# A change to a kernel

A Trainium2 kernel in raw Bass. Each change is traced through the code before it is run; then its result is given, and at the end why.

## The inputs

From the reference program:

~~~python
D_MODEL = 1024
BATCH = 1
SEQ = 512
DEPTH = 2
HEAD_DIM = 64
ROPE_DIM = HEAD_DIM // 4
ROPE_THETA = 500000.0
Q_BLOCK = 128
LN_EPS = 1e-5
DIFF_HEADS = 4
NSA_HEADS = 8
NSA_KV_HEADS = 2
NSA_CMP_LEN = 32
NSA_CMP_STRIDE = 16
NSA_CMP_HIDDEN = 256
NSA_SEL_LEN = 64
NSA_TOPK = 8
NSA_WINDOW = 512
NSA_Q_BLOCK = 64
NSA_N_BRANCH = 3
NSA_BIG = 1e4
NEG = -1e30
FOX_HEADS = D_MODEL // HEAD_DIM
FOX_WIDTH = FOX_HEADS * HEAD_DIM
D_FF = 4 * D_MODEL
ALPHA = (2 * DEPTH) ** 0.25
BETA = (8 * DEPTH) ** -0.25
N_EVEN = (DEPTH + 1) // 2
N_ODD = DEPTH // 2
DIFF_QK = DIFF_HEADS * 2 * HEAD_DIM
DIFF_V = DIFF_HEADS * 2 * HEAD_DIM
NSA_Q = NSA_HEADS * HEAD_DIM
NSA_KV = NSA_KV_HEADS * HEAD_DIM
EVEN_SPLITS = (DIFF_QK, DIFF_QK, DIFF_V, NSA_Q, NSA_KV, NSA_KV, NSA_KV, NSA_KV, NSA_KV, NSA_KV, NSA_HEADS * NSA_N_BRANCH)
EVEN_COLS = sum(EVEN_SPLITS)
EVEN_MIX = DIFF_V + NSA_Q
ODD_SPLITS = (FOX_WIDTH, FOX_WIDTH, FOX_WIDTH, FOX_HEADS)
ODD_COLS = sum(ODD_SPLITS)
DEPTH_2 = 1
def setup_inputs(seed=0):
    out = dict(first_inputs(seed))
    for name, value in second_inputs(seed + 1).items():
        if name != "x":
            out[name + "_2"] = value
    return out
def setup_inputs(seed=0):
    import zlib
    import numpy as np
    out = dict(_drawn_inputs(seed))
    spreads = {}
    factors = {'diff_subln': 23.651,
     'nsa_pe': 30.325,
     'nsa_cmp_b1': 56.516,
     'ctx_2': 8.0,
     'c_ctx_2': 8.0,
     'b_ada_2': 4.245,
     'ssd_conv_b_2': 8.0,
     'ssd_dt_bias_2': 3.251,
     'ssd_d_2': 35.161,
     'ssd_norm_w_2': 4.602,
     'pool_scale_2': 8.0,
     'ln1_b_2': 2.776,
     'ffn_conv_b_2': 8.0,
     'ln2_b_2': 2.852,
     'nsa_cmp_w1': 2.95}
    for name, (base, spread) in spreads.items():
        noise = np.random.default_rng([zlib.crc32(name.encode()), seed]).standard_normal(out[name].shape)
        drawn = base * np.exp(spread * noise) if base else spread * noise
        out[name] = __import__('jax').numpy.asarray(drawn.astype(out[name].dtype))
    for name, factor in factors.items():
        out[name] = (out[name] * factor).astype(out[name].dtype)
    return out
~~~

## The kernel

This version passes the check below. Parts that the changes do not touch are left out, as marked.

~~~python
import math
from contextlib import ExitStack
import numpy as np
import concourse.bass as bass
from concourse import mybir
F32 = mybir.dt.float32
F32R = mybir.dt.float32r
ALU = mybir.AluOpType
ACT = mybir.ActivationFunctionType
AX = mybir.AxisListType
P = 128
D = 1024
S = 512
TT = S // P
KT = D // P
# ... lines 16 to 33 left out
def shape_constants():
    half = 8
# ... lines 36 to 94 left out
        self.total, self.base, self.before, self.own = {}, {}, {}, {}
    def add(self, stage, **counts):
        self.before[stage] = dict(self.total)
        for what, n in counts.items():
            self.base[stage, what] = self.total.get(what, 0)
            self.own[stage, what] = n
            self.total[what] = self.total.get(what, 0) + n
# ... lines 102 to 105 left out
def build(nc, A, out, debug=None):
    where = A["where"]
    st = Stages()
    st.add("proj0", quarters=24, act=24)
# ... lines 110 to 123 stand in the diff
    st.add("out2", quarters=8, dve=8, ln=40, std=8, norm=4)
    st.add("x5", tr=8)
    st.add("ffn2", quarters=88, act=44, hidden=22, dve=8, ln=28, std=4)
# ... lines 127 to 131 left out
    MLPS = ("mlp0", "mlp1")
# ... lines 133 to 150 left out
    for stage, order in LN_ORDER.items():
        assert len(order) == {"out2": 40, "mlp1": 52, "ln_ctx": 12}.get(stage, 28)
    NORMS = ("out0", "mlp0", "out1", "mlp1", "out2", "ffn2")
    UPS, UNITS = 32, 16
    NORMAL = {"mlp0": 8, "mlp1": 10}
    LINEAR = [("U", c) for c in range(6)]
# ... lines 157 to 166 left out
    AT = {x: n for n, x in enumerate(LINEAR)}
# ... lines 168 to 170 left out
    for kind, u in SPLITS[FIRST_SUM:]:
        STAGED += [(kind, u)] if kind != "C" else []
        STAGED += [("C", u - 6)] if kind == "S" and u >= 6 else [("C", u + 8)] if kind == "C" and 2 <= u < 8 else []
    MLP_STAGED, MLP_ENDS = len(STAGED), 4
    C_ROWS = (1, 2, 0, 3)
    HELD_IN = {"mlp0": {8: (0, 1), 9: (4, 3), 10: (8, 5), 11: (None, 4), 12: (None, 5), 13: (None, 6), 14: (12, 7), 15: (None, 7)},
               "mlp1": {10: (4, 3), 11: (8, 5), 12: (None, 6), 13: (None, 7), 14: (None, 8), 15: (None, 9)}}
    LAST_PASS = {"mlp0": (13, 11, 12, 15, 8, 9, 10, 14), "mlp1": (12, 14, 15, 13, 10, 11)}
    ADA_SUM_BEHIND = {6: 0, 9: 1, 12: 2, 15: 3, 19: 4, 22: 5, 25: 6, 28: 7}
    ADA_TURN_BEHIND = {17: 0, 30: 1}
# ... lines 181 to 187 stand in the diff
        step = [c for c, (j, ks) in ADA_STEPS.items() if j == job and k in ks][0]
        ADA_LOAD_BEHIND.setdefault(min(step + 4, UPS - 1), []).append(load)
    FFN = ffn_order()
    UP_AT = {m: n for n, (kind, m) in enumerate(FFN) if kind == "up"}
    DVE_LOWS = FFN.index(("down1", 2))
    DOWN_AT = {(kind, k): n for n, (kind, k) in enumerate(FFN) if kind != "up"}
    SPLIT0, TILE0, at, tiles_at = {}, {}, 0, 0
    for stage, n, n_tiles in (("proj0", 24, 6), ("out0", 8, 6), ("mlp0", MLP_QUARTERS, 0), ("proj1", 28, 6), ("out1", 8, 6), ("mlp1", MLP_QUARTERS, 0), ("w_in", 20, 3), ("out2", 8, 6),
# ... lines 196 to 212 left out
    with ctx:
# ... lines 214 to 217 left out
        def sem(name):
            return ctx.enter_context(nc.semaphore(name))
# ... lines 220 to 231 left out
        XT = sb("XT", [P, KT, S])
        ring = sb("ring", [P, 2, 4096])
# ... lines 234 to 251 left out
        scratch = wide[:, 26:28, :].rearrange("p a b -> p (a b)")
# ... lines 253 to 278 left out
        G = [pb(f"G{i}") for i in range(4)]
        TR = [pb(f"TR{i}") for i in range(2)]
        OB = [pb(f"OB{i}") for i in range(2)]
# ... lines 282 to 291 left out
        x_in = [sem(f"x_tile_{t}_in") for t in range(TT)]
        xt_in = [sem(f"x_features_{n}_in") for n in range(4)]
# ... lines 294 to 297 left out
        quarters = sem("slab_quarters_used")
        act_out = sem("psum_emptied_by_scalar")
        dve_out = sem("psum_emptied_by_vector")
# ... lines 301 to 314 left out
        w_lo = sem("weight_low_parts")
        xt_hi = sem("xt_high_parts")
        up_in = [sem(f"up_weights_{n}_in") for n in range(4)]
# ... lines 318 to 324 stand in the diff
        raw_sums = sem("down_weight_sums")
        hid_sums = sem("hidden_block_sums")
        staged_h = sem("hidden_block_high_parts")
        staged_l = sem("hidden_block_low_parts")
# ... lines 329 to 417 left out
        def high_split(act, stage, n, first=False):
# ... lines 419 to 421 left out
            elif stage in MLPS:
                act.wait_ge(up_in[n], 16 * ((15 if n < 2 else 1) * MLPS.index(stage) + 1))
# ... lines 424 to 431 left out
            nc.scalar.activation(quarter_part(weights(stage, n)[0], stage, n), quarter_part(raw_quarter(stage, n), stage, n), ACT.Copy).then_inc(w_hi, 1)
        def low_split(eng, tt_, stage, n):
            Q = SPLIT0[stage] + n
            eng.wait_ge(w_hi, Q + 1)
            wh, wl = weights(stage, n)
            tt_(out=quarter_part(wl, stage, n), in0=quarter_part(raw_quarter(stage, n), stage, n), in1=quarter_part(wh, stage, n), op=ALU.subtract).then_inc(w_lo, 1)
        def turn_bank(t, h, stage=None):
# ... lines 439 to 444 left out
        def tile_wait(eng, stage, n0, slab_, t):
            if t < TT - 1:
                eng.wait_ge(tile_done, TILE0[stage] + (TT - 1) * slab_ + t + 1)
            else:
                eng.wait_ge(quarters, st(stage, "quarters") + n0 + 4)
        def n_quarters(stage):
            return len(FFN)
        def hid(c):
            return wide[:, c, :]
# ... lines 454 to 457 left out
        def quarters_in(eng, stage, n):
            eng.wait_ge(quarters, st(stage, "quarters") + n)
# ... lines 460 to 476 left out
        def staged_at(stage, x, u):
            return MLPS.index(stage) * MLP_STAGED + STAGED.index((x, u)) + 1
        def block_high(act, stage, x, u):
# ... lines 480 to 484 left out
            elif x == "B":
                act.wait_ge(hid_sums, 4 * (UNITS * i + u + 1))
                quarters_in(act, stage, AT["U", UPS - 1] + 1 if u < 3 else AT["D", UNITS - 1] + 1 if u == 3 else AT["B", u - 4] + 1)
                src, dst = both(wide, u, 256), pair_of(staged_pair(x, u)[0])
            elif x == "S":
                act.wait_ge(hid_sums, 4 * (UNITS * i + u + 1))
                quarters_in(act, stage, AT["U", UPS - 1] + 1 if u < 4 else AT["S", u - 4] + 1)
                src, dst = unit(u)[:, 0, :], staged_pair(x, u)[0]
            else:
                act.wait_ge(hid_last, UNITS * i + u + 1)
                act.wait_ge(staged_l, staged_at(stage, "S", u))
                src, dst = unit(u)[:, 1:3, :], unit_r(u)[:, 0::3, :]
            nc.scalar.activation(dst, src, ACT.Copy).then_inc(staged_h, 1)
        def block_low(dve, stage, x, u):
            dve.wait_ge(staged_h, staged_at(stage, x, u))
# ... lines 500 to 505 left out
            nc.vector.tensor_tensor(out=lo, in0=src, in1=hi, op=ALU.subtract).then_inc(staged_l, 1)
# ... lines 507 to 510 left out
        def down_count(stage, u):
            i = MLPS.index(stage)
            return 16 * (i + 1 if u == 14 else 8 * i + 8 if u == 15 else (7 if u % 2 else 8) * i + u // 2 + 1)
        def mlp_raw(kind, u):
            if kind == "U":
                r = u if u < 4 else u % 2
                return ring[:, 1, r * 1024:(r + 1) * 1024]
            if kind == "D":
                return raw_down(u)[:, 0:1024]
# ... lines 520 to 526 stand in the diff
            i = MLPS.index(stage)
            if kind == "U":
                eng.wait_ge(up_in[u % 2], 16 * (15 * i + u // 2))
            elif kind == "D":
                eng.wait_ge(down_in[down_slot(u)], down_count(stage, u))
# ... lines 532 to 538 stand in the diff
            if kind == "S":
                r = 0 if u == UNITS - 1 else 3
                return [x[:, r, 512 * (u % 2):512 * (u % 2) + 512] for x in (Wh, Wl)]
            if kind == "C" and u >= NORMAL[stage]:
# ... lines 543 to 546 left out
            else:
                r = C_ROWS[u % 4] if kind == "C" else u % 3 if kind == "B" else 3 if (kind, u) == ("D", 15) else AT[kind, u] % 4
# ... lines 549 to 559 left out
        def mlp_high(act, stage, kind, u):
            mlp_landed(act, stage, kind, u)
            quarters_in(act, stage, weights_free(stage, kind, u))
            nc.scalar.activation(mlp_weights(stage, kind, u)[0], mlp_raw(kind, u), ACT.Copy).then_inc(w_hi, 1)
        def mlp_low(dve, stage, kind, u):
            dve.wait_ge(w_hi, SPLIT0[stage] + SPLIT_AT[kind, u] + 1)
            wh, wl = mlp_weights(stage, kind, u)
            nc.vector.tensor_tensor(out=wl, in0=mlp_raw(kind, u), in1=wh, op=ALU.subtract).then_inc(w_lo, 1)
        P1B, P2B = (TR[0], TR[1]), (OB[0], OB[1])
        P7B, P5B, P6B = (G[0], G[1]), (G[2], G[3]), P2B
# ... lines 570 to 624 left out
        def context_bank(n):
            bank, half = ((0, 0), (0, 1), (1, 0), (1, 1), (0, 0), (1, 0), (2, 0))[n]
# ... lines 627 to 717 left out
        def stage_high(act, n):
# ... lines 719 to 722 left out
            for x, src in ((0, QT), (2, KTT)):
                nc.scalar.activation(staged(n)[:, x, :], src[:, n, :], ACT.Copy).then_inc(staged_hi, 1)
        def fox_scalar(act):
# ... lines 726 to 733 left out
            def scale(n):
                act.wait_ge(pair_rec, 4 * n + 4)
                for e in range(2):
                    p = pair_scores(n, e, 3)
                    nc.scalar.activation(p, p, ACT.Copy, scale=rsp[:, n % 2, 3, e:e + 1]).then_inc(pair_scaled_act, 1)
            def mixed_high(n):
# ... lines 740 to 742 left out
                nc.scalar.activation(mixed(n)[0], OB[n % 2][:, :], ACT.Copy).then_inc(mix_hi, 1)
# ... lines 744 to 1172 left out
        def even_gpsimd(gp):
# ... lines 1174 to 1186 left out
            def normed_low(i):
                gp.wait_ge(even_normed_hi, i + 1)
                hi, lo = mixed(i)
                tt(out=lo, in0=wide[:, 8 + i, :], in1=hi, op=ALU.subtract).then_inc(even_normed_lo, 1)
# ... lines 1191 to 1298 left out
        def modulated_low(eng, tt_, stage, t, halves=(0, 1)):
            for h in halves:
                eng.wait_ge(xt_hi, X_HIGH[stage] + high_place(stage, t, h))
                x = [y[:, 4 * h:4 * h + 4, t * P:(t + 1) * P] for y in (XTl, XTh)]
                tt_(out=x[0], in0=modulated(stage, t, h).rearrange("p (b c) -> p b c", b=4), in1=x[1], op=ALU.subtract).then_inc(tr_out, 1)
# ... lines 1304 to 1312 left out
        def gpsimd_second(gp, gain_bias):
            tt = nc.gpsimd.tensor_tensor
            for h in range(2):
                b = slice(4 * h, 4 * h + 4)
                gp.wait_ge(s_twoa, A2.of(f"cth{h}"))
                gp.wait_ge(quarters, st("mlp1", "quarters") + AT["C", 9] + 1)
# ... lines 1319 to 1383 left out
            def low_hidden(p):
                if 0 <= p < 22:
                    gp.wait_ge(hid_hi, h0 + p + 1)
                    y = SUMS[2 * (p % 2)].rearrange("p (a n) -> p a n", a=2)
                    tt(out=hidden_both(HALF[1], p), in0=y, in1=hidden_both(HALF[0], p), op=ALU.subtract).then_inc(hidden, 1)
# ... lines 1389 to 1399 left out
        def tensor_second(pe, stage_start, slab_wait, token_slab, token_slab_by_tile, normalized, first_quarters):
            mm_, tr_ = nc.tensor.matmul, nc.tensor.transpose
            Q0, q0, v = SPLIT0["w_in"], st("w_in", "quarters"), st("mlp1", "dve")
# ... lines 1403 to 1408 left out
            def main_product(n, c=slice(0, S)):
                w = halves_of(n)
# ... lines 1411 to 1422 stand in the diff
            main_product(1, slice(0, 2 * P))
            for n in (2, 3):
# ... lines 1425 to 1528 left out
            def chunk_states(c, x, *free):
                pe.wait_ge(s_two, V2.of(f"xm{c}{x}"))
                for eng, name in free:
                    pe.wait_ge(*((s_two, V2.of(name)) if eng == "V" else (s_twoa, A2.of(name))))
# ... lines 1533 to 1927 left out
        def vector_second(dve, down_wait, layer_norm, first_half):
# ... lines 1929 to 2109 left out
            def gated_residual(x, ps, g, at, alpha=ALPHA_2):
                dve.wait_ge(dve_out, at + (st("out2", "dve") - 1))
                tt(out=ogf, in0=ps, in1=g, op=ALU.mult).then_inc(res_steps, 1)
                dve.wait_ge(res_steps, at)
                stt(out=x, in0=x, scalar=alpha, in1=ogf, op0=ALU.mult, op1=ALU.add).then_inc(dve_out, 1)
# ... lines 2115 to 2120 left out
            def modulated_second(t):
# ... lines 2122 to 2131 left out
                tt(out=lo, in0=y, in1=hi, op=ALU.subtract).then_inc(tr_out, 1)
# ... lines 2133 to 2168 left out
        def _(sp):
            def features(n):
                sp.dma_start(x_raw[:, 2 * n:2 * n + 2, :], A["x_features"][:, 2 * n:2 * n + 2, :]).then_inc(xt_in[n], 16)
            def raw_chunks(first, last, ahead):
                with sp.Fori(0, (last - first) // 2) as i:
                    for s in range(2):
                        sp.wait_ge(w_lo, i * 4 + (2 * first + 2 * s - 2 + ahead))
                        sp.wait_ge(xt_in[0], 16)
                        sp.dma_start(ring[:, 1, s * 2048:(s + 1) * 2048], A["chunks"][bass.ds(i * 2 + (first + s), 1), :, :].rearrange("o p c -> p (o c)")).then_inc(raw_in[s], 16)
            def raw_chunk(c):
                sp.dma_start(ring[:, 1, (c % 2) * 2048:(c % 2 + 1) * 2048], A["chunks"][c]).then_inc(raw_in[c % 2], 16)
            def mlp_loads(stage, start):
                i, Q, q = MLPS.index(stage), SPLIT0[stage], st(stage, "quarters")
                scratch = A["down_sums"][i]
                def up(c):
                    sp.dma_start(mlp_raw("U", c), A["ups"][i, c]).then_inc(up_in[c if c < 4 else c % 2], 16)
# ... lines 2185 to 2193 left out
                def down(u):
                    if u == 0:
                        sp.wait_ge(w_lo, Q + 4)
                    elif u == 1:
                        sp.wait_ge(ln_dve, LN_PLACE[NORMS[NORMS.index(stage) - 1], "bi", TT - 1])
# ... lines 2199 to 2205 left out
                def low_made(x):
                    sp.wait_ge(w_lo, Q + SPLIT_AT[x] + 1)
                def first_sums(u):
                    if u < 2:
                        low_made(("U", UPS - 2 + u))
                    elif u == 2:
                        sp.wait_ge(quarters, q + AT["U", UPS - 1] + 1)
                    else:
                        low_made(("B", u - 3))
                    sp.wait_ge(sums_stored[down_slot(u)], down_count(stage, u))
                    sp.dma_start(mlp_raw("B", u), scratch[u, :, 1024:2048]).then_inc(first_sums_in[u % 3], 16)
                def sixth_sums(u):
# ... lines 2218 to 2230 stand in the diff
                        low_made(("C", u - 8))
                    x = mlp_raw("C", u)
                    sp.dma_start(x[:, 0:512], scratch[u, :, 512:1024]).then_inc(last_sums_in[u % 8], 16)
# ... lines 2234 to 2299 left out
            sp.dma_start(ring[:, 1, :], A["slabs"][1]).then_inc(slab_in[1], 16)
# ... lines 2301 to 2313 left out
            mlp_loads("mlp0", lambda: sp.wait_ge(even_scored, 8 * N_EVEN))
# ... lines 2315 to 2317 left out
            mlp_loads("mlp1", lambda: sp.wait_ge(pair_scored, 8 * N_FOX))
            raw_chunks(RAW0["w_in"] // 2 + 2, RAW0["out2"] // 2, SPLIT0["w_in"] - RAW0["w_in"])
            sp.wait_ge(w_lo, SPLIT0["out2"])
            sp.dma_start(ring[:, 1, 0:2048], A["slabs"][SLAB["dft"][0], :, 0:2048]).then_inc(slab_in[1], 16)
# ... lines 2322 to 2331 left out
        def _(gp):
# ... lines 2333 to 2358 left out
            def block_sums(stage, gain):
                tt, i = nc.gpsimd.tensor_tensor, MLPS.index(stage)
                def weight_sums(u):
                    n, x = 4 * (UNITS * i + u), raw_down(u)
                    b11, b21, b12, b22 = (x[:, c:c + 512] for c in (0, 512, 1024, 1536))
                    gp.wait_ge(down_in[down_slot(u)], down_count(stage, u))
                    tt(out=b22, in0=b22, in1=b12, op=ALU.subtract).then_inc(raw_sums, 1)
                    gp.wait_ge(raw_sums, n + 1)
                    tt(out=b12, in0=b12, in1=b11, op=ALU.subtract).then_inc(raw_sums, 1)
                    gp.wait_ge(w_lo, SPLIT0[stage] + SPLIT_AT["D", u] + 1)
                    gp.wait_ge(raw_sums, n + 2)
                    tt(out=b11, in0=b22, in1=b11, op=ALU.add).then_inc(raw_sums, 1)
                    gp.wait_ge(raw_sums, n + 3)
# ... lines 2372 to 2383 stand in the diff
                    tt(out=a21, in0=a11, in1=a21, op=ALU.add).then_inc(hid_last, 1)
                if stage == "mlp1":
                    gpsimd_inputs(gp)
            block_sums("mlp0", lambda: gain_bias(1, A["ln_gain"][0, 1, :], A["ln_bias"][0, 1, :]))
# ... lines 2388 to 2402 left out
        def _(pe):
            def slab_wait(s, pairs=0):
                pe.wait_ge(slab_in[s % 2], pairs * 16 + 16 * (s // 2 + 1))
            def stage_start(stage):
# ... lines 2407 to 2410 left out
                if v:
                    pe.wait_ge(dve_out, v)
# ... lines 2413 to 2419 stand in the diff
                    elif t == 2 and stage == "x5":
                        pe.wait_ge(tr_out, base + 3 + h)
# ... lines 2422 to 2429 left out
            def normalized(before, stage, t):
                if stage in ("x4", "x5"):
                    pe.wait_ge(ln_norm, st(before, "norm") + t + 1)
# ... lines 2433 to 2436 left out
            def first_quarters(before, tr_stage, stage, first_tile, outs):
# ... lines 2438 to 2441 left out
                for c in (slice(0, 2 * P), slice(2 * P, S)):
                    if c.start:
                        pe.wait_ge(tr_out, st(tr_stage, "tr") + 8)
                    for m, o in enumerate(outs):
                        if c.start == 0:
                            pe.wait_ge(dve_out, st.before[stage]["dve"] + m - 3)
# ... lines 2448 to 2523 left out
                pe.wait_ge(ada_copied, part + 1)
                nc.tensor.transpose(G[3][:, P:2 * P], ADA_SUM[1][:, 0:P], ident).then_inc(ada_turned, 1)
# ... lines 2526 to 2532 stand in the diff
                    for t in range(2):
                        mm = nc.tensor.transpose(TR[(b // 2) % 2][:, (b % 2) * CTX + t * P:(b % 2) * CTX + (t + 1) * P], ctok[:, t, b * P:(b + 1) * P], ident)
                    if b % 2:
                        mm.then_inc(tr_ready, 1)
            def mlp_products(stage, ada, after):
                Q, a, v = SPLIT0[stage], st(stage, "act"), st(stage, "dve")
                def block(bank, t, left, right, first, last):
# ... lines 2540 to 2548 left out
                def ready(kind, x, u):
                    pe.wait_ge(w_lo, Q + SPLIT_AT[kind, u] + 1)
                    pe.wait_ge(staged_l, staged_at(stage, x, u))
# ... lines 2552 to 2582 left out
                def sixth(u):
                    ready("S", "S", u)
                    if u == 0:
                        pe.wait_ge(dve_out, v + 2)
# ... lines 2587 to 2600 left out
                def third(u, ts, last=False):
                    ready("C", "C", u)
                    for t in ts:
                        mm = block(P3B[t], t, last_left(u, 1), rights("C", u, 1), u == 0, last)
                    return mm
                def fourth(u, ts, last=False):
                    ready("C", "C", u)
                    for t in ts:
# ... lines 2609 to 2621 stand in the diff
                for t in range(2):
                    for u in range(normal, UNITS):
                        mm = third(u, (t,), u == UNITS - 1)
                    mm.then_inc(prod_done, 1)
                    after(t)
                for u in range(normal, UNITS):
                    mm = fourth(u, (0,), u == UNITS - 1)
# ... lines 2629 to 2651 left out
            hid = wide[:, 28, :]
# ... lines 2653 to 2660 left out
            def cmp_turn():
                pe.wait_ge(s_smalla, SMALLA["hid"])
# ... lines 2663 to 2706 left out
            pe.wait_ge(tr_out, st("x2", "tr") + 8)
# ... lines 2708 to 2716 left out
        def _(act):
# ... lines 2718 to 2742 left out
            def split_copy(stage, t):
                base = st(stage, "tr")
                for h in range(2):
                    act.wait_ge(tr_ready, base + 2 * t + h + 1)
                    nc.scalar.activation(XTh[:, 4 * h:4 * h + 4, t * P:(t + 1) * P], turn_bank(t, h)[:, :].rearrange("p (b c) -> p b c", b=4),
                                         ACT.Copy).then_inc(xt_hi, 1)
# ... lines 2749 to 2776 left out
            def mlp_scalar(stage):
                q, a = st(stage, "quarters"), st(stage, "act")
                done = 4
                for c in range(UPS):
# ... lines 2781 to 2789 left out
                    act.wait_ge(quarters, q + AT["U", c] + 1)
                    if c == UPS - 1:
                        block_high(act, stage, "B", 0)
                    nc.scalar.activation(hid(c), G[3 if c == 3 else c if c < 3 else (c - 1) % 3][:, :], ACT.Relu).then_inc(act_out, 1)
                    act.wait_ge(act_out, a + c + 1)
                    nc.scalar.activation(hid(c), hid(c), ACT.Square).then_inc(hid_made, 1)
                mlp_high(act, stage, "D", 15)
                block_high(act, stage, "0", 15)
                for kind, u in SPLITS[FIRST_SUM:]:
                    mlp_high(act, stage, kind, u)
                    if kind != "C":
                        block_high(act, stage, kind, u)
                    if kind == "S" and u >= 6:
# ... lines 2803 to 2808 stand in the diff
                            root(0)
                            root(1)
                        elif (kind, u) == ("B", 12):
                            apply(0, ctok)
                            apply(1, ctok)
                        elif (kind, u) == ("C", 9):
                            act.wait_ge(s_two, V2.of("mod3"))
                            modulate_context(0)
                        elif (kind, u) == ("C", 12):
                            modulate_context(1)
            for n in range(4):
                act.wait_ge(xt_in[n], 16)
                for k in (2 * n, 2 * n + 1):
                    nc.scalar.activation(XTh[:, k, :], x_raw[:, k, :], ACT.Copy).then_inc(xt0_hi, 1)
# ... lines 2823 to 2825 left out
            for g in range(24):
# ... lines 2827 to 2849 left out
                nc.scalar.activation(dst_ap, G[g % 4][:, 0:dst_ap.free_size()], ACT.Copy, scale=scale).then_inc(act_out, 1)
# ... lines 2851 to 2856 left out
            def cmp_hidden_out():
                act.wait_ge(quarters, st("cmp", "quarters") + 8)
                nc.scalar.activation(wide[:, 28, :], OB[1][:, :], ACT.Copy).then_inc(s_smalla, 1)
# ... lines 2860 to 2864 left out
            def cmp_tanh():
                act.wait_ge(gelu_steps, 3)
                nc.scalar.activation(scratch[:, 768:1016], scratch[:, 768:1016], ACT.Tanh, scale=math.sqrt(2 / math.pi)).then_inc(s_smalla, 1)
# ... lines 2868 to 2880 left out
            for g in range(24):
# ... lines 2882 to 2894 left out
                nc.scalar.activation(o, G[(g + 1) % 4][:, :], ACT.Copy, scale=sc_).then_inc(act_out, 1)
# ... lines 2896 to 2913 left out
        def _(dve):
# ... lines 2915 to 2925 left out
            def residual(stage, alpha, h, t):
                tile_wait(dve, stage, 4 * h, h, t)
                nc.vector.scalar_tensor_tensor(out=X[:, t, h * 512:(h + 1) * 512], in0=X[:, t, h * 512:(h + 1) * 512], scalar=alpha,
                                               in1=BANKS[1 - h][t][:, :], op0=ALU.mult, op1=ALU.add).then_inc(dve_out, 1)
            def first_half(stage, t, residual_of):
                residual_of(t)
                dve.wait_ge(dve_out, st.total_until(stage, "dve", 7 - t))
# ... lines 2933 to 2964 left out
            def xt_low_tile(stage, done, t):
                for h in range(2):
                    dve.wait_ge(xt_hi, done + 2 * t + h + 1)
                    x = [y[:, 4 * h:4 * h + 4, t * P:(t + 1) * P] for y in (XTl, XTh)]
                    nc.vector.tensor_tensor(out=x[0], in0=turn_bank(t, h)[:, :].rearrange("p (b c) -> p b c", b=4), in1=x[1],
                                            op=ALU.subtract).then_inc(tr_out, 1)
            def between(stage, done, early):
                if early:
                    return {("ga", t): (lambda t=t: xt_low_tile(stage, done, t - 1)) for t in (1, 2)}
                return {("ga", 3): lambda: (xt_low_tile(stage, done, 0), xt_low_tile(stage, done, 1))}
            def down_wait(stage, t):
                if t < TT - 1:
# ... lines 2977 to 2986 stand in the diff
                V2.do("csz", nc.vector.memset(CS2.bitcast(F32), 0.0))
                V2.do("roz", nc.vector.memset(ROWOF.bitcast(F32), 0.0))
                dve.wait_ge(s_two, V2.of("roz"))
                for n in range(4):
                    r = slice(32 * n, 32 * n + 32)
                    V2.do(f"ro{n}", nc.vector.tensor_copy(ROWOF[r, 0, :], ident[r, 32 * n:32 * n + 16]))
                    V2.do(f"rm{n}", nc.vector.tensor_scalar(ROWOF[r, 1, :], ident[r, 32 * n:32 * n + 16], -1.0, None, ALU.mult))
                V2.do("idr", nc.vector.tensor_copy(IDENTR, ident))
                for x, mask in enumerate(("upper", "lower")):
                    V2.do(f"nev{x}", nc.vector.tensor_scalar(NEVER[:, x, :], tab(mask), -1.0, 1.0e30, ALU.add, ALU.mult))
            def hidden_sums(stage, u):
                tt, n = nc.vector.tensor_tensor, 4 * (UNITS * MLPS.index(stage) + u)
                a11, a21 = hid(2 * u)[:, 0:256], hid(2 * u)[:, 256:512]
                a12, a22 = hid(2 * u + 1)[:, 0:256], hid(2 * u + 1)[:, 256:512]
                dve.wait_ge(staged_l, staged_at(stage, "0", u))
                tt(out=a22, in0=a21, in1=a22, op=ALU.add).then_inc(hid_sums, 1)
                dve.wait_ge(hid_sums, n + 1)
                tt(out=a21, in0=a11, in1=a21, op=ALU.subtract).then_inc(hid_sums, 1)
                dve.wait_ge(hid_sums, n + 2)
                tt(out=a11, in0=a22, in1=a11, op=ALU.subtract).then_inc(hid_sums, 1)
                dve.wait_ge(hid_sums, n + 3)
                tt(out=a12, in0=a12, in1=a11, op=ALU.subtract).then_inc(hid_sums, 1)
# ... lines 3009 to 3014 stand in the diff
                        ins = nc.vector.scalar_tensor_tensor(out=x, in0=x, scalar=alpha, in1=bank[:, :], op0=ALU.mult, op1=ALU.add)
                    else:
                        ins = nc.vector.tensor_tensor(out=x, in0=x, in1=bank[:, :], op=sign)
                    ins.then_inc(dve_out, 1)
                def early(t, half, n):
                    dve.wait_ge(dve_out, v + n)
                    nc.vector.bn_stats(stat[:, t, half, :], X[:, t, half * 512:(half + 1) * 512]).then_inc(ln_dve, 1)
                done = 4
                for c in range(UPS):
# ... lines 3024 to 3027 left out
                    while c and done <= min(AT["U", c] + 3, AT["B", 0]):
# ... lines 3029 to 3032 left out
                    elif c % 2 and c >= 5:
                        hidden_sums(stage, (c - 5) // 2)
                    if c in ADA_COPY:
                        ada_copy(ada + ADA_COPY[c])
                    if c in ADA_MOVE:
# ... lines 3038 to 3048 stand in the diff
                        block_low(dve, stage, kind, u)
                    if kind == "S" and u >= 6:
                        block_low(dve, stage, "C", u - 6)
                    if kind == "C" and 2 <= u < 8:
                        block_low(dve, stage, "C", u + 8)
                    if (kind, u) == ("B", 3):
                        quarters_in(dve, stage, AT["D", 15] + 1)
                        for t in range(2):
# ... lines 3057 to 3065 stand in the diff
                    elif (kind, u) == ("B", 8) and stage == "mlp1":
                        dve.wait_ge(s_ctx, 16)
                        layer_norm("ln_ctx", EPS_2, src=ctok, ops=slice(0, 10))
# ... lines 3069 to 3109 stand in the diff
                def own(op, t):
                    dve.wait_ge(ln_dve, LN_PLACE[stage, op, t])
                started = LN_ORDER[stage][:TT] == EARLY
                for op, t in LN_ORDER[stage][TT if started or stage in MLPS else 0:][ops]:
# ... lines 3114 to 3118 left out
                    if op in ("s0", "s1"):
# ... lines 3120 to 3122 left out
                        elif (h or not started) and not mark and residual_of is not None:
# ... lines 3124 to 3127 left out
                            if stage == "out2":
                                dve.wait_ge(dve_out, st("out2", "dve") + MIX_AT[h, t])
                            else:
                                dve.wait_ge(dve_out, st.total_until(stage, "dve", (TT - 1 - t) if started else 2 * (TT - 1 - t) + 1 - h))
# ... lines 3132 to 3170 left out
            for n in range(4):
                for k in (2 * n, 2 * n + 1):
                    dve.wait_ge(xt0_hi, k + 1)
                    nc.vector.tensor_tensor(out=XTl[:, k, :], in0=x_raw[:, k, :], in1=XTh[:, k, :], op=ALU.subtract).then_inc(xt0_lo, 1)
# ... lines 3175 to 3258 left out
            def least_cmp(i):
                r = slice(8 * i, 8 * i + 8)
                step(nc.vector.tensor_reduce(pcm[:, 0, r], pcv[:, r, :], AX.X, ALU.min))
                step(nc.vector.tensor_tensor(out=pcv[:, r, :], in0=pcv[:, r, :], in1=pcm[:, 0, r].unsqueeze(2).to_broadcast([P, 8, N_CMP]), op=ALU.subtract), wait=False)
# ... lines 3263 to 3281 left out
            xt_low_tile("x2", 8, 2)
            xt_low_tile("x2", 8, 3)
# ... lines 3284 to 3328 left out
def kernel(**inputs):
# ... lines 3330 to 3392 left out
    A = {n: nc.dram_tensor(n, v.shape, F32, kind="ExternalInput").ap() for n, v in arrays.items()}
    A["where"] = where
    A["down_sums"] = nc.dram_tensor("down_sums", (2, 16, P, 2048), F32, kind="Internal").ap()
# ... lines 3396 to 3399 left out
~~~

## The check

Each version is built for the chip and then run in the instruction-level simulator with its race detector on. The run must end, and the outputs must be finite and agree with the reference within bounds. A version can fail by a data race, a semaphore race, a deadlock, NaN or inf, wrong values, a read of memory that it has not written, or a refusal by the build. The simulator fills memory that was never written with NaN and refuses most reads of bytes that still belong to an earlier tile.

## Change 1, to the kernel above

~~~diff
--- before.py
+++ after.py
@@ -110,14 +110,14 @@
     st.add("cmp", quarters=8, act=4)
     st.add("out0", quarters=8, dve=8, ln=28, std=4)
     st.add("x1", tr=8)
-    st.add("mlp0", quarters=96, act=32, dve=28, ln=28, std=4)
+    st.add("mlp0", quarters=96, act=32, dve=24, ln=28, std=4)
     st.add("x2", tr=8)
     st.add("proj1", quarters=28, act=25)
     st.add("out1", quarters=8, dve=8, ln=28, std=4)
     st.add("x3", tr=8)
     st.add("ln_ctx", ln=12, std=2, norm=2)
     st.add("x_ctx", tr=4)
-    st.add("mlp1", quarters=96, act=32, dve=28, ln=52, std=8, norm=4)
+    st.add("mlp1", quarters=96, act=32, dve=24, ln=52, std=8, norm=4)
     st.add("x4", tr=8)
     st.add("w_in", quarters=20)
     st.add("dft", quarters=4)
@@ -181,7 +181,7 @@
     ADA_STEPS = {1: (0, (0,)), 2: (0, (1, 2)), 3: (0, (3, 4, 5)), 4: (0, (6, 7)), 5: (1, (0, 1, 2)), 6: (1, (3, 4, 5)), 7: (1, (6, 7))}
     for job, c in ((2, 8), (3, 11), (4, 14), (5, 18), (6, 21), (7, 24)):
         ADA_STEPS.update({c: (job, (0, 1, 2)), c + 1: (job, (3, 4, 5)), c + 2: (job, (6, 7))})
-    ADA_COPY, ADA_MOVE = {17: 0, 30: 1}, {18: 0, 31: 1}
+    ADA_COPY, ADA_MOVE = {16: 0, 29: 1}, {18: 0, 31: 1}
     ADA_LOAD_BEHIND = {}
     for load in range(2, 32):
         job, k = (load - 2) // 4, 2 * ((load - 2) % 4) + 1
@@ -318,7 +318,8 @@
         down_in = [sem(f"down_weights_{n}_in") for n in range(3)]
         sums_stored = [sem(f"weight_sums_{n}_stored") for n in range(3)]
         first_sums_in = [sem(f"first_weight_sums_{n}_in") for n in range(3)]
-        sixth_sums_in = [sem(f"sixth_weight_sums_{n}_in") for n in range(2)]
+        sixth_sums_in = [sem(f"sixth_weight_sums_{n}_in") for n in range(3)]
+        first_copied = sem("first_product_copied")
         last_sums_in = [sem(f"last_weight_sums_{n}_in") for n in range(8)]
         hid_last = sem("hidden_last_block_sums")
         hid_made = sem("mlp_hidden_squared")
@@ -520,7 +521,7 @@
             if kind == "B":
                 return (ring[:, 1, 0:1024], ring[:, 1, 1024:2048], ring[:, 0, 3072:4096])[u % 3]
             if kind == "S":
-                return XT[:, 6 + u % 2, :]
+                return XT[:, 6 + u % 2, :] if u < 15 else ring[:, 1, 1024:1536]
             a, r = C_RAW[u % 8]
             return ring[:, a, r * 1024:(r + 1) * 1024]
         def mlp_landed(eng, stage, kind, u):
@@ -532,7 +533,7 @@
             elif kind == "B":
                 eng.wait_ge(first_sums_in[u % 3], 16 * ((6, 5, 5)[u % 3] * i + u // 3 + 1))
             elif kind == "S":
-                eng.wait_ge(sixth_sums_in[u % 2], 16 * (8 * i + u // 2 + 1))
+                eng.wait_ge(sixth_sums_in[2 if u == 15 else u % 2], 16 * (i + 1 if u == 15 else (8, 7)[u % 2] * i + u // 2 + 1))
             else:
                 eng.wait_ge(last_sums_in[u % 8], 32 * (2 * i + u // 8 + 1))
         def mlp_weights(stage, kind, u):
@@ -1411,12 +1412,12 @@
                 return split_products(main_bank(n)[0:16 if n == 0 else P, c],
                                       [(w[0][:, k, :], w[1][:, k, :], XTh[:, k, c], XTl[:, k, c]) for k in range(KT)])
             pe.wait_ge(s_twog, G2.of("ctl1"))
-            pe.wait_ge(dve_out, v + 26)
+            pe.wait_ge(dve_out, v + 22)
             for n in range(3):
                 context_product(n)
             normalized("mlp1", "x4", 2)
             context_product(3)
-            pe.wait_ge(dve_out, v + 28)
+            pe.wait_ge(dve_out, v + 24)
             pe.wait_ge(tr_out, st("x4", "tr") + 4)
             main_product(0, slice(0, 2 * P))
             normalized("mlp1", "x4", 3)
@@ -2218,13 +2219,13 @@
                     if u < 2:
                         sp.wait_ge(quarters, q + AT["U", UPS - 1] + 1)
                     else:
-                        low_made(("S", u - 2))
-                    sp.dma_start(mlp_raw("S", u), scratch[u, :, 0:512]).then_inc(sixth_sums_in[u % 2], 16)
+                        low_made(("S", u - 2) if u < 15 else ("B", 13))
+                    sp.dma_start(mlp_raw("S", u), scratch[u, :, 0:512]).then_inc(sixth_sums_in[2 if u == 15 else u % 2], 16)
                 def last_sums(u):
                     if u < 2:
                         sp.wait_ge(sums_stored[0], down_count(stage, 15))
                     elif u < 5:
-                        low_made(("B", (15, 13, 14)[u - 2]))
+                        low_made((("B", 15), ("S", 15), ("B", 14))[u - 2])
                     elif u < 8:
                         sp.wait_ge(quarters, q + AT[(("B", 13), ("B", 15), ("S", 15))[u - 5]] + 1)
                     else:
@@ -2372,12 +2373,27 @@
                     tt(out=b21, in0=b11, in1=b21, op=ALU.subtract).then_inc(raw_sums, 1)
                     gp.wait_ge(raw_sums, n + 4)
                     gp.dma_start(A["down_sums"][i, u], x).then_inc(sums_stored[down_slot(u)], 16)
+                def hidden_sums(u):
+                    n = 4 * (UNITS * i + u)
+                    a11, a21 = hid(2 * u)[:, 0:256], hid(2 * u)[:, 256:512]
+                    a12, a22 = hid(2 * u + 1)[:, 0:256], hid(2 * u + 1)[:, 256:512]
+                    gp.wait_ge(staged_l, staged_at(stage, "0", u))
+                    gp.wait_ge(hid_sums, n)
+                    tt(out=a22, in0=a21, in1=a22, op=ALU.add).then_inc(hid_sums, 1)
+                    gp.wait_ge(hid_sums, n + 1)
+                    tt(out=a21, in0=a11, in1=a21, op=ALU.subtract).then_inc(hid_sums, 1)
+                    gp.wait_ge(hid_sums, n + 2)
+                    tt(out=a11, in0=a22, in1=a11, op=ALU.subtract).then_inc(hid_sums, 1)
+                    gp.wait_ge(hid_sums, n + 3)
+                    tt(out=a12, in0=a12, in1=a11, op=ALU.subtract).then_inc(hid_sums, 1)
                 for u in range(UNITS):
                     weight_sums(u)
                 if stage == "mlp1":
                     gp.wait_ge(sums_stored[2], down_count(stage, 14))
                     gp.dma_start(ctok, A["ctx_2"].rearrange("o (t p) d -> p (o t) d", p=P)).then_inc(s_ctx, 16)
                 gain()
+                for u in (14, 15):
+                    hidden_sums(u)
                 for u in range(UNITS):
                     gp.wait_ge(staged_l, staged_at(stage, "B", u))
                     a11, a21 = hid(2 * u)[:, 0:256], hid(2 * u)[:, 256:512]
@@ -2413,7 +2429,7 @@
             def turn(stage, src, t):
                 base = st(stage, "tr")
                 if t == 1 and stage in ("x2", "x4"):
-                    pe.wait_ge(dve_out, st("mlp0" if stage == "x2" else "mlp1", "dve") + 24)
+                    pe.wait_ge(dve_out, st("mlp0" if stage == "x2" else "mlp1", "dve") + 16)
                 for h in range(2):
                     if t >= 2 and stage == "x4":
                         pe.wait_ge(xt_hi, X_HIGH["x4"] + high_place("x4", t - 2, h))
@@ -2526,7 +2542,7 @@
             def turn_context(r):
                 if r == 0:
                     pe.wait_ge(ln_norm, st("ln_ctx", "norm") + 2)
-                    pe.wait_ge(dve_out, st("mlp1", "dve") + 10)
+                    pe.wait_ge(dve_out, st("mlp1", "dve") + 8)
                 else:
                     pe.wait_ge(tr_out, st("x_ctx", "tr") + 2)
                 for b in range(4 * r, 4 * r + 4):
@@ -2609,13 +2625,13 @@
                         mm = block(P4B[t], t, last_left(u, 0), rights("C", u, 0), u == 0, last)
                     return mm
                 normal = NORMAL[stage]
-                pe.wait_ge(dve_out, v + 14)
+                pe.wait_ge(dve_out, v + 8)
                 third(0, (0, 1))
                 for u in range(normal):
                     if u + 1 < normal:
                         third(u + 1, (0, 1))
                     if u == 0:
-                        pe.wait_ge(dve_out, v + 18)
+                        pe.wait_ge(dve_out, v + 12)
                     fourth(u, (0, 1)).then_inc(quarters, 1)
                     if stage == "mlp1" and u in (3, 6):
                         turn_context(u // 3 - 1)
@@ -2803,6 +2819,10 @@
                         block_high(act, stage, "C", u - 6)
                     if kind == "C" and 2 <= u < 8:
                         block_high(act, stage, "C", u + 8)
+                    if (kind, u) == ("S", 13):
+                        quarters_in(act, stage, AT["B", 13] + 1)
+                        for t in range(2):
+                            nc.scalar.activation(XT[:, t, :], P1B[t][:, :], ACT.Copy).then_inc(first_copied, 1)
                     if stage == "mlp1":
                         root, apply = context_norm()
                         if (kind, u) == ("B", 9):
@@ -2977,10 +2997,11 @@
                     dve.wait_ge(tile_done, TILE0[stage] + t + 1)
                 else:
                     dve.wait_ge(quarters, st(stage, "quarters") + n_quarters(stage))
-            def scale_columns():
+            def modulation_columns():
                 dve.wait_ge(ada_moved, 8)
                 for n, c in enumerate((8, 32, 56)):
                     V2.do(f"mod{n + 1}", nc.vector.tensor_scalar(modc[:, c:c + 8], modc[:, c:c + 8], 1.0, None, ALU.add))
+            def constant_columns():
                 V2.do("halfw", nc.vector.tensor_scalar(cols2[:, 84:116], cols2[:, 84:116], 0.5, None, ALU.mult))
                 V2.do("bdz", nc.vector.memset(bd[:, :, :], 0.0))
                 V2.do("pwz", nc.vector.memset(poolw[:, :, :], 0.0))
@@ -3009,6 +3030,7 @@
             def mlp(stage, alpha, ada, hooks={}):
                 q, v = st(stage, "quarters"), st(stage, "dve")
                 ends = MLPS.index(stage) * MLP_ENDS
+                A_SUM, B_SUM = (XT[:, a:a + 2, :] for a in (0, 2))
                 def evacuate(t, half, bank, first=False, sign=ALU.add):
                     x = X[:, t, half * 512:(half + 1) * 512]
                     if first:
@@ -3038,11 +3060,9 @@
                         ada_move(ada + ADA_MOVE[c])
                     if c in ADA_STEPS:
                         ada_steps_of(ada + ADA_STEPS[c][0] // 4, ADA_STEPS[c][0] % 4, ADA_STEPS[c][1])
-                hidden_sums(stage, 14)
                 block_low(dve, stage, "B", 0)
                 mlp_low(dve, stage, "D", 15)
                 block_low(dve, stage, "0", 15)
-                hidden_sums(stage, 15)
                 for kind, u in SPLITS[FIRST_SUM:]:
                     mlp_low(dve, stage, kind, u)
                     if kind != "C":
@@ -3057,9 +3077,6 @@
                             evacuate(t, 0, P2B[t], first=True)
                     elif kind == "S" and u < 2:
                         evacuate(u, 1, P1B[u], first=True)
-                    elif kind == "B" and 4 <= u < 6:
-                        for half in range(2):
-                            evacuate(u - 2, half, P1B[u - 4], first=True)
                     elif kind == "S" and 2 <= u < 4:
                         dve.wait_ge(dve_out, v + u - 1)
                         evacuate(u - 2, 0, P1B[u - 2])
@@ -3069,41 +3086,54 @@
                     elif (kind, u) == ("B", 11) and stage == "mlp1":
                         layer_norm("ln_ctx", EPS_2, src=ctok, ops=slice(10, 12))
                     elif kind == "B" and 12 <= u < 14:
-                        early(u - 12, 0, u - 3)
+                        early(u - 12, 0, u - 7)
                     elif (kind, u) == ("S", 15):
                         dve.wait_ge(prod_done, ends + 1)
+                        dve.wait_ge(first_copied, 2 * MLPS.index(stage) + 2)
+                        for t in range(2):
+                            nc.vector.tensor_tensor(out=A_SUM[:, t, :], in0=A_SUM[:, t, :], in1=P7B[t][:, :], op=ALU.add).then_inc(dve_out, 1)
+                        quarters_in(dve, stage, AT["B", 15] + 1)
+                        dve.wait_ge(dve_out, v + 4)
+                        for t in range(2):
+                            evacuate(t, 1, P5B[t])
+                        for t in range(2):
+                            evacuate(2 + t, 1, P5B[t], first=True)
+                    elif (kind, u) == ("C", 4):
+                        quarters_in(dve, stage, AT["S", 15] + 1)
                         dve.wait_ge(dve_out, v + 8)
                         for t in range(2):
-                            for half in range(2):
-                                evacuate(2 + t, half, P7B[t])
-                        quarters_in(dve, stage, AT["B", 15] + 1)
+                            nc.vector.tensor_tensor(out=B_SUM[:, t, :], in0=A_SUM[:, t, :], in1=P6B[t][:, :], op=ALU.add).then_inc(dve_out, 1)
+                    elif (kind, u) == ("C", 5):
+                        dve.wait_ge(dve_out, v + 10)
+                        for t in range(2):
+                            evacuate(t, 1, P6B[t])
+                    elif (kind, u) == ("C", 6):
                         dve.wait_ge(dve_out, v + 14)
                         for t in range(2):
-                            evacuate(t, 1, P5B[t])
-                            evacuate(2 + t, 1, P5B[t])
-                    elif kind == "C" and 4 <= u < 7:
-                        dve.wait_ge(dve_out, v + 18)
-                        quarters_in(dve, stage, AT["S", 15] + 1)
+                            evacuate(2 + t, 0, B_SUM[:, t, :], first=True)
+                    elif (kind, u) == ("C", 7):
                         for t in range(2):
-                            evacuate(*((2 + t, 1), (2 + t, 0), (t, 1))[u - 4], P6B[t])
-                    elif (kind, u) == ("C", 7):
+                            evacuate(2 + t, 1, B_SUM[:, t, :])
+                    elif (kind, u) == ("C", 8):
                         early(2, 1, 19)
                         early(3, 1, 20)
-                    if (kind, u) == ("C", 8) and stage == "mlp1":
-                        scale_columns()
+                    if stage == "mlp1" and (kind, u) == ("C", 8):
+                        modulation_columns()
+                if stage == "mlp1":
+                    constant_columns()
                 def last_tile(t, half):
                     if t < 2:
                         dve.wait_ge(prod_done, ends + 2 + t)
-                        dve.wait_ge(dve_out, v + 23 + t)
+                        dve.wait_ge(dve_out, v + 15 + t)
                         evacuate(t, 1, P3B[t])
                     else:
                         if t == 2:
                             dve.wait_ge(prod_done, ends + 4)
                         else:
                             quarters_in(dve, stage, MLP_QUARTERS)
-                        dve.wait_ge(dve_out, v + 19 + t)
+                        dve.wait_ge(dve_out, v + 15 + t)
                         evacuate(t, 0, P4B[t - 2], sign=ALU.subtract)
-                    dve.wait_ge(dve_out, v + 25 + t)
+                    dve.wait_ge(dve_out, v + 21 + t)
                 layer_norm(stage, LN_EPS, residual_of=last_tile, eps_then=EPS_2, hooks=hooks)
             norms = [0]
             def layer_norm(stage, eps, src=X, residual_of=None, eps_then=None, hooks={}, ops=slice(0, None)):
~~~

### Trace

1. The diff, in order.
 - Stage totals: `dve=28` becomes 24 for both MLPs.
 - `ADA_COPY` moves from {17, 30} to {16, 29}.
 - New semaphores: a third `sixth_sums_in` and `first_copied`.
 - The raw slot of S15 moves from `XT[:,7]` to `ring[:,1,1024:1536]`, with new landing counts.
 - `tensor_second` waits become v+22 and v+24.
 - Load gates change for S15 and for `last_sums(3)`.
 - GpSimd takes `hidden_sums` of units 14 and 15.
 - PE waits change: `turn` to v+16, `turn_context` to v+8, third to v+8, fourth to v+12.
 - ScalarE copies P1B into XT rows 0 and 1 at S13.
 - `scale_columns` is split in two.
 - `evacuate` is regrouped through `A_SUM` (XT rows 0-1) and `B_SUM` (XT rows 2-3).

2. Does the new `dve_out` numbering add up?
 - B3 gives v+1, v+2. S0, S1 give 3, 4. S2, S3 give 5, 6.
 - S15: two A_SUM adds, 7, 8; `evacuate(t, 1, P5B[t])` 9, 10; `evacuate(2 + t, 1, P5B[t], first=True)` 11, 12.
 - C4: B_SUM 13, 14. C5: 15, 16. C6: 17, 18. C7: 19, 20. The four `last_tile` writes are 21 to 24.
 - The total is 24, as declared.

3. Are the waits on that count right on VectorE?
 - `early(u - 12, 0, u - 7)` waits for 5 and 6, the last writes of X[0,0] and X[1,0].
 - S15 waits v+4 before X[t,1]. C4 waits v+8 for A_SUM. C5 waits v+10 for X[t,1]. C6 waits v+14 for B_SUM, which also covers X[2+t,1] (12) for C7.
 - `early(2, 1, 19)` and `early(3, 1, 20)` name the C7 writes.
 - `last_tile` waits 15, 16 for X[t,1] and 17, 18 for X[2,0], X[3,0], then 21 to 24. Every read-after-write has its count.

4. Is the sum still the same?
 - Previously tiles 2 and 3 took P1, P7 and P6 in both halves, with P5 added in half 1.
 - Now half 0 gets B_SUM = P1+P7+P6, and half 1 gets P5 plus B_SUM.
 - `alpha` is applied once per half: with P5 for half 1, with B_SUM for half 0. X[t,1] keeps P1+P5+P6. The P3 and P4 steps are unchanged. The values agree up to rounding.

5. Are PSUM banks released correctly?
 - P7B is last read by the A_SUM adds, at 8. Third waited for 14, the old end of P7B, and now waits 8. P5B ends at 12, and fourth waits 12. P6B (OB) ends at 16, and `turn` waits 16.
 - P1B (TR) is last read by the ScalarE copy. `turn_context` waits v+8, and the A_SUM adds follow `dve.wait_ge(first_copied, 2 * MLPS.index(stage) + 2)`, so 8 implies both copies. For mlp1 the target is 4, which is 2+2.
 - In `tensor_second`, v+26 and v+28 each drop by four, matching last_tile 1 and 3.

6. Can the ScalarE read of TR collide with a VectorE read of TR? The Trainium skill on PSUM warns that two engines reading one bank and quadrant at once raise an error. The VectorE reads of TR are at S0 to S3. ScalarE first waits `quarters` for B13; that product needs B13's `w_lo`, made by a later VectorE instruction. The PSUM page states that VectorE queues are strict FIFO, and the increment fires on completion. The evacuations at S0 to S3 precede it, assuming SPLITS places them before B13; that list is left out, but the old `early` count at B12 rested on the same order.

7. Are XT rows 0 to 3 free then? The first printed XT user in this phase is raw S in rows 6 and 7. Rows 0-1 are first written after B13's products and rows 2-3 after S15's. What `staged_pair` occupies is left out, so exact freedom cannot be traced. On the far side, C7's reads are followed by the waits for v+19 and v+20, ahead of the layer norm whose result gates `turn`. `modulate_context` waits for `mod3`, which comes after the same waits. Later writers of XT through that path are ordered.

8. Does the S15 slot move hold?
 - `ring[:,1,1024:1536]` is half of B slot 1, whose last holder is B13 (13 % 3 = 1). The load waits `low_made(("B", 13))`; low follows high, so both readers are done.
 - `last_sums(3)` formerly waited for B13 and now waits for S15's low part, so the region is protected.
 - Counts: even u 0..14 make 8 loads, odd 1..13 make 7, and slot 2 makes one. The expression gives 16·(8i+u//2+1), 16·(7i+u//2+1) and 16·(i+1). For i=1, u=13 it is 16·14, which is right.
 - Could SP stall on C3 before S15's load? The issue list is left out; C4 already waits for S15's product, which suggests S15 precedes it.

9. Do the GpSimd hidden sums race or deadlock?
 - VectorE now makes u = (c-5)//2 for c = 5..31, so 0..13, reaching 56. GpSimd waits `hid_sums` 56 and `staged_l` of ("0", 14), then increments to 60, and to 64 for u = 15. Each dependent step waits for the former one, which the GPSIMD page asks for across cores.
 - ScalarE's waits up to 56 can be met only by VectorE, since GpSimd holds until 56. In mlp1 VectorE starts from 64; ScalarE's B15 of mlp0 waited for 64, and that passed through `staged_h` to VectorE.
 - ("0", 15) is staged before the SPLITS loop, independent of units 14 and 15. GpSimd reaches this after `gain()`, which already preceded the `hid_last` loop. No cycle is visible.
 - The operands are SBUF, legal for GpSimd.

10. Do the ADA copies precede their sums? The sum behind U15 is index 3 and behind U28 index 7, so VectorE copies at 16 and 29 follow them; PE turns behind 17 and 30. PE's U15 does not need VectorE past its own split. No loop forms.

11. Does splitting the columns lose an order? `mod1` to `mod3` stay at C8, before ScalarE's C9. The remaining V2 steps keep their relative order, moved after the loop, and no printed V2 step lies between.

12. Weighing: no printed line yields a fault. The riskiest new access is ScalarE's copy of P1B into XT rows 0-1, closed by the `quarters` wait for B13 and by `first_copied` towards VectorE. What remains open is the unseen tenancy of the XT rows and the load order. The forecast is a pass.

Verdict before the run: it passes the check (chance of passing: 77 in 100).

### Result

The version passed the check. It also gave the right result on a Trainium2 chip.

## Why change 1 passed

A near version failed with a semaphore race:

~~~text
SemaphoreRace: SP (I-435) increments semaphore 150:sixth_weight_sums_1_in from 112 to 128 and is not ordered after Activation (I-13715)'s wait for it >= 112, which can be met by SP (I-425) (incremented it to 112) and also by this update: on hardware the wait may pass after either.
~~~

From that version to this one:

~~~diff
--- before.py
+++ after.py
@@ -319,5 +319,5 @@
         sums_stored = [sem(f"weight_sums_{n}_stored") for n in range(3)]
         first_sums_in = [sem(f"first_weight_sums_{n}_in") for n in range(3)]
-        sixth_sums_in = [sem(f"sixth_weight_sums_{n}_in") for n in range(2)]
+        sixth_sums_in = [sem(f"sixth_weight_sums_{n}_in") for n in range(3)]
         first_copied = sem("first_product_copied")
         last_sums_in = [sem(f"last_weight_sums_{n}_in") for n in range(8)]
@@ -534,5 +534,5 @@
                 eng.wait_ge(first_sums_in[u % 3], 16 * ((6, 5, 5)[u % 3] * i + u // 3 + 1))
             elif kind == "S":
-                eng.wait_ge(sixth_sums_in[u % 2], 16 * (8 * i + u // 2 + 1))
+                eng.wait_ge(sixth_sums_in[2 if u == 15 else u % 2], 16 * (i + 1 if u == 15 else (8, 7)[u % 2] * i + u // 2 + 1))
             else:
                 eng.wait_ge(last_sums_in[u % 8], 32 * (2 * i + u // 8 + 1))
@@ -2221,5 +2221,5 @@
                     else:
                         low_made(("S", u - 2) if u < 15 else ("B", 13))
-                    sp.dma_start(mlp_raw("S", u), scratch[u, :, 0:512]).then_inc(sixth_sums_in[u % 2], 16)
+                    sp.dma_start(mlp_raw("S", u), scratch[u, :, 0:512]).then_inc(sixth_sums_in[2 if u == 15 else u % 2], 16)
                 def last_sums(u):
                     if u < 2:
~~~

The place most easily broken is S15's raw load. Its gate changed from `low_made(("S", u - 2))`, which was S13, to `("B", 13)`, because its raw slot moved to `ring[:,1,1024:1536]`, the slot B13 vacates. The old gate did a second job: S13's low part follows its high part (`mlp_low` waits on `w_hi`), and the high part follows ScalarE's wait on S13's load. So S15's increment came after that wait.

With the new gate nothing orders the increment after ScalarE's wait, or after the increments which that wait counts. The near version kept both loads on one semaphore: `sixth_sums_in[u % 2]` with 16·(8i + u//2 + 1). For i = 0, u = 13 the wait is for 112, the value in the message; S15's load moves 112 to 128. The checker says the wait can be met by either SP increment. That the waiting Activation is S13's split is likely, by this count.

The passing version gives S15 `sixth_sums_in[2 if u == 15 else u % 2]` and counts odd units at 7 per MLP, so no increment for S15 lands on the semaphore S13 waits for. The rule comes from the message; the Trainium skill's page on DMA agrees, since two DMAs in flight on one semaphore can satisfy a wait early, and asks for one semaphore per in-flight slot.

The trace in hindsight. The forecast was right. Step 8 is the nearest to the deciding line: its counts (8, 7 and 1 loads; 16·14 for i=1, u=13) recount correctly, but it checked totals only and did not ask why S15 needs its own semaphore once its gate no longer passes through S13. The doubts left open in steps 7 and 8, the tenancy of XT rows 0 to 3 and whether S15's load is issued before C3's, are settled for the checker by the pass, and the right result on the chip agrees. Steps 6, 7 and 8 leaned on left-out lines: the order in SPLITS, `staged_pair`, and the load order.

To carry over. When a DMA's gate is moved to an earlier event, check whether the old gate also ordered its semaphore increment after an earlier wait on the same semaphore; if so, and the new gate orders the increment after neither that wait nor the increments it counts, the wait as it stands can be met by either increment; a semaphore of its own with both counts redone cures it, and so does a gate that restores one of those orders.
